# A change to a kernel

A Trainium2 kernel in raw Bass. Each change is traced through the code before it is run; then its result is given, and at the end why.

## The inputs

From the reference program:

~~~python
D_MODEL = 1024
BATCH = 1
SEQ = 128
DEPTH = 1
DEC_BATCH = 1
DEC_SEQ = 2048
PAST_LEN = 256
GRID_W = 64
MIX_POOL = D_MODEL // 2
POOL_WINDOWS = (2, 4, 8, 16)
N_POOL_GROUPS = len(POOL_WINDOWS)
POOL_GROUP_CH = MIX_POOL // N_POOL_GROUPS
SSD_INNER = D_MODEL - MIX_POOL
SSD_HEAD_DIM = 64
SSD_HEADS = SSD_INNER // SSD_HEAD_DIM
SSD_GROUPS = 2
SSD_STATE = 128
CONV_K = 5
CHUNK = 128
CONV_DIM = SSD_INNER + 2 * SSD_GROUPS * SSD_STATE
D_IN_PROJ = MIX_POOL + SSD_INNER + CONV_DIM + 2 * SSD_HEADS
N_EXPERTS = 16
EXPERT_FF = D_MODEL
CAPACITY_FACTOR = 2
N_MOD = 6
POS_BASE = 10000.0
EPS = 1e-6
kernel_name = 'hybrid_pool_ssd_ec_diffusion_step'
~~~

The reference program's inputs, by name, type and shape:

~~~text
x_prompt: float32 [1, 128, 1024]
x_sample: float32 [1, 2048, 1024]
state_ssm_fwd: float32 [1, 1, 8, 64, 128]
state_ssm_bwd: float32 [1, 1, 8, 64, 128]
c: float32 [1, 1024]
c_ctx: float32 [1024]
norm_mix_g: float32 [1, 1024]
w_ada: float32 [1, 1024, 6144]
b_ada: float32 [1, 6144]
w_in: float32 [1, 1024, 2064]
pool_w: float32 [1, 4, 128, 128]
pool_scale: float32 [1, 512]
conv_w: float32 [1, 5, 1024]
conv_b: float32 [1, 1024]
a_log_fwd: float32 [1, 8]
a_log_bwd: float32 [1, 8]
dt_bias_fwd: float32 [1, 8]
dt_bias_bwd: float32 [1, 8]
d_skip: float32 [1, 8]
ssm_norm_g: float32 [1, 512]
w_out: float32 [1, 1024, 1024]
norm_ffn_g: float32 [1, 1024]
w_router: float32 [1, 1024, 16]
w_gate: float32 [1, 16, 1024, 1024]
w_up: float32 [1, 16, 1024, 1024]
w_down: float32 [1, 16, 1024, 1024]
final_norm_g: float32 [1024]
~~~

## The kernel

This version passes the check below. Parts that the changes do not touch are left out, as marked.

~~~python
from contextlib import ExitStack
import numpy as np
import concourse.bass as bass
from concourse import mybir
F32 = mybir.dt.float32
F32R = mybir.dt.float32r
BF16 = mybir.dt.bfloat16
I32 = mybir.dt.int32
U32 = mybir.dt.uint32
ALU = mybir.AluOpType
ACT = mybir.ActivationFunctionType
AX_X = mybir.AxisListType.X
P = 128
D = 1024
KD = D // P
# ... lines 16 to 19 left out
MOD_T = 6 * KD
MIXC = 16
H, HD, NS = 8, 64, 128
HH = 2 * H
# ... lines 24 to 32 left out
C_LAT, C_CTX, G_MIX, G_FFN, G_FIN, G_SSM, S_POOL, B_CONV, W_CONV = 0, 8, 16, 24, 32, 40, 44, 48, 56
# ... lines 34 to 36 left out
SH_A, SC_A, G_A, SH_M, SC_M, G_M = (n * KD for n in range(6))
# ... lines 38 to 40 left out
def over_tiles(eng, count, tasks, lead=2):
    lag_most = max(lag for _, lag in tasks)
    lo = (lag_most + lead + 1) // 2 * 2
    hi = count // 2 * 2
    def step(t, b, j):
        for fn, lag in tasks:
            if isinstance(t, int) and not 0 <= t - lag < count:
# ... lines 48 to 50 left out
    if hi - lo < 4:
        lo = hi = count + lag_most
# ... lines 53 to 58 left out
    for t in range(hi, count + lag_most):
# ... lines 60 to 88 left out
class Kit:
# ... lines 90 to 94 left out
    def ps(self, name, shape, dt=F32):
# ... lines 96 to 99 left out
    def sems(self, name, n):
        return [self.sem(f"{name}{k}") for k in range(n)]
# ... lines 102 to 106 left out
    nc.clear_and_free_semaphores(Kit.used)
    nc.all_engine_barrier()
    Kit.used.clear()
# ... lines 110 to 115 stand in the diff
ROW_SLOT = (1, 0, 2, 3)
NSTART = 3
STRIP = 32
CHUNK_TILES = (3, 3, 3, 4, 4)
CHUNK_LAST = tuple(sum(CHUNK_TILES[:m + 1]) - 1 for m in range(5))
CHUNKS = [(P * (CHUNK_LAST[m] + 1 - n), P * n) for m, n in enumerate(CHUNK_TILES)]
NM = len(CHUNKS)
# ... lines 123 to 129 left out
STEADY = [("conv", t) for t in range(2, 8)] + [("pool", p) for p in POOLS] + [("z", n) for n in range(1, 4)]
NS_COL = len(STEADY)
# ... lines 132 to 144 left out
def early_group(m, q):
    return NM * 0 + 4 * m + q
def steady_group(j, m):
    return 4 * NM + NM * j + m
def bank_of(s):
    r = s - 4 * NM
    if 0 <= r < NM * Z_AT:
# ... lines 152 to 158 left out
def early_order():
    events, turned = [], NSTART
    for m in range(NM):
        while turned < NT and turned <= CHUNK_LAST[m] + (1 if m else 0):
            events.append(("turn", turned))
            turned += 1
        for q in range(4):
# ... lines 166 to 168 left out
            if m + 1 < NM and turned < NT and turned <= CHUNK_LAST[m + 1] + 1:
# ... lines 170 to 180 left out
def front(nc, g, io):
    with ExitStack() as ctx:
        k = Kit(nc, ctx, "front")
        bada, scond = k.sb("bada", [P, MOD_T]), k.sb("scond", [P, KD, STRIP])
        sel_dt = k.sb("sel_dt", [2 * HH, HH])
        stat = k.sb("stat", [P, 2, 4])
        sel = stat[:, :, 3]
# ... lines 188 to 198 stand in the diff
            whi.append(k.sb(f"whi{buf}", [P, KD, P], F32R))
            wraw.append(shared(f"wraw{buf}", [P, KD, P]))
            wlo.append(k.sb(f"wlo{buf}", [P, KD, P], F32R))
        dtraw = shared("dtraw", [P, KD, 2 * HH])
# ... lines 203 to 208 stand in the diff
            prow, pcol = ke.sb("prow", [P, 2, 512]), ke.sb("pcol", [P, 512])
            pack, packb = ke.sb("pack", [NCOL, P]), ke.sb("packb", [MOD_T, P])
            row, ones_row = ke.sb("row", [1, NROW]), ke.sb("ones_row", [1, P])
            wa_slots = ke.sb("wa", [P, NB_FIRST, KD, 512])
            mod_row = ke.sb("mod_row", [P, NB_FIRST, 512])
# ... lines 214 to 221 left out
        ht = shared("ht", [P, KD, T])
        hlo = k.sb("hlo", [P, KD, T], F32R)
        ps = k.ps("ps", [P, 8, 512])
# ... lines 225 to 231 stand in the diff
        def sems(*names):
            return [k.sem(n) for n in names]
        vectors_loaded, consts_made, ones_made, turned, cols_copied, cond_ready, sel_made = sems(
            "vectors_loaded", "consts_made", "ones_made", "turned", "cols_copied", "cond_ready", "sel_made")
        wa_loaded = k.sems("wa_loaded", NB_FIRST)
        block_done, block_copied, mod_turned, mod_chain = sems("block_done", "block_copied", "mod_turned", "mod_chain")
        x_loaded, pos_loaded, pcol_loaded = k.sems("x_loaded", 2), k.sems("pos_loaded", 2), k.sem("pcol_loaded")
        xs_stored = k.dma_sems("xs_stored", 2)
        row_added = k.sem("row_added")
        pos_added, ssq_done, std_done, rstd_done, xn_done, xt_done = sems(
            "pos_added", "ssq_done", "std_done", "rstd_done", "xn_done", "xt_done")
        ht_act, ht_dve, hi_done, lo_done = sems("ht_act", "ht_dve", "hi_done", "lo_done")
        dtw_loaded, w_loaded = k.sem("dtw_loaded"), k.sems("w_loaded", 3)
        whi_done, wlo_done = k.sems("whi_done", 4), k.sems("wlo_done", 4)
        macro_done, u_done, dt_turned, dt_copied = sems("macro_done", "u_done", "dt_turned", "dt_copied")
        z_stored = k.dma_sem("z_stored")
# ... lines 248 to 259 stand in the diff
        hb_stored = k.dma_sems("hb_stored", NB_H)
        g.back_stored = [(hb_stored[b], 16 * len(range(b, N_BACK + 1, NB_H))) for b in range(NB_H)]
        late_stored, z3_stored = k.dma_sem("late_stored"), k.dma_sem("z3_stored")
        w_in = io["w_in"][0].rearrange("(k p) n -> p k n", p=P)
        w_ada = io["w_ada"][0].rearrange("(k p) n -> p k n", p=P)
        mixed = io["mixed"]
        x_lat, x_ctx = io["x_sample"][0], io["x_prompt"][0]
        vecs = [
# ... lines 268 to 277 left out
            (row[:, 0:8], io["dt_bias_fwd"]), (row[:, 8:16], io["dt_bias_bwd"]),
            (row[:, 16:24], io["a_log_fwd"]), (row[:, 24:32], io["a_log_bwd"]),
# ... lines 280 to 286 stand in the diff
        def w_buffer(j):
            return j % 2
# ... lines 289 to 291 left out
        def _(sp):
# ... lines 293 to 328 left out
            sp.dma_start(dtraw[:, :, HH:2 * HH], w_in[:, :, 2048:2048 + HH]).then_inc(dtw_loaded, 16)
# ... lines 330 to 334 left out
            for i in range(4, NT):
                store_x(i - 2)
# ... lines 337 to 354 stand in the diff
                else:
                    sp.wait_ge(macro_done, steady_group(j - 1, 0))
# ... lines 357 to 360 left out
            def store_back(n):
                sp.dma_start(io["back"][n, :, :], hb[:, n % NB_H, :]).then_inc(hb_stored[n % NB_H], 16)
# ... lines 363 to 375 stand in the diff
            for n in range(NB_X):
                load_back(n)
            sp.wait_ge(st_copied, 1)
            store_back(0)
            for at in GAPS:
# ... lines 381 to 385 left out
                if at == (11, 0):
                    load_column(NS_COL - 1)
                if j == NS_COL - 1:
# ... lines 389 to 396 left out
        def _(pool):
            pool.memset(g.ident[:, :], 0.0).then_inc(ones_made, 1)
            pool.memset(g.ones[:, :], 1.0).then_inc(ones_made, 1)
            pool.memset(ones_row[:, :], 1.0).then_inc(ones_made, 1)
            pool.memset(g.eps[:, :], EPS).then_inc(ones_made, 1)
            pool.memset(scond[:, :, :], 0.0).then_inc(ones_made, 1)
# ... lines 403 to 405 left out
            pool.affine_select(out=g.tri_le[:, :], in_=g.ones[:, :], compare_op=ALU.is_ge, fill=0.0,
                               base=0, pattern=[[1, P]], channel_multiplier=-1).then_inc(consts_made, 1)
            pool.affine_select(out=g.tri_ge[:, :], in_=g.ones[:, :], compare_op=ALU.is_ge, fill=0.0,
# ... lines 409 to 429 left out
            def load_piece(x):
# ... lines 431 to 433 left out
                pool.dma_start(zst[:, 0:n], mixed[4, :, t0:t0 + n]).then_inc(z_back, 16)
            def store_piece(x):
# ... lines 436 to 442 stand in the diff
            store_piece(0)
            load_piece(1)
# ... lines 445 to 448 left out
            store("z", 2, 1, u, u_stored[1], (u_done, steady_group(Z_AT + 1, NM)))
# ... lines 450 to 455 left out
            g.mixed_stored = [(z_stored, 16 * (NM + 1)), (u_stored[0], 32), (z3_stored, 16 * (NM + 1)), (u_stored[1], 32),
                              (late_stored, 16 * NM)]
        @block.tensor
        def _(pe):
# ... lines 460 to 473 left out
            def group(s, m, buf):
# ... lines 475 to 479 left out
                if buf is None:
                    for kk in range(KD):
                        for q, h in enumerate((hhi, hlo)):
                            mm = pe.matmul(ps[0:2 * HH, out, 0:n], dtw[:, kk, :], h[:, kk, t0:t0 + n],
                                           start=(kk == 0 and q == 0), stop=(kk == KD - 1 and q == 1))
                else:
                    for kk in range(KD):
                        for q, (wt, h) in enumerate(((whi, hhi), (whi, hlo), (wlo, hhi))):
                            mm = pe.matmul(ps[:, out, 0:n], wt[buf][:, kk, :], h[:, kk, t0:t0 + n],
                                           start=(kk == 0 and q == 0), stop=(kk == KD - 1 and q == 2))
                mm.then_inc(macro_done, 1)
            def dt_turn(m):
                pe.wait_ge(sel_made, 2)
                pe.wait_ge(u_done, early_group(m, 0) + 1)
                for q in range(CHUNK_TILES[m]):
                    i = CHUNKS[m][0] // P + q
# ... lines 496 to 523 stand in the diff
            pe.transpose(ps_bada, packb[:, :], g.ident[0:MOD_T, 0:MOD_T]).then_inc(turned, 1)
            pe.matmul(ps_row, ones_row[:, :], row[:, :], start=True, stop=True).then_inc(turned, 1)
            def block_product(n):
                pe.wait_ge(wa_loaded[n], 16)
                for kk in range(KD):
                    strip = slice(STRIP * (kk % 4), STRIP * (kk % 4) + STRIP)
                    mm = pe.matmul(ps[strip, 4 + n, :], scond[:, kk, :], wa(n)[:, kk, :], start=(kk < 4), stop=(kk >= 4))
                mm.then_inc(block_done, 1)
# ... lines 532 to 540 left out
            keep_running(pe, g, ps[:, 7, 0:P], 24)
# ... lines 542 to 546 left out
            keep_running(pe, g, ps[:, 4, 0:P], 8)
            turn(2, 1)
            keep_running(pe, g, ps[:, 4, 0:P], 16)
            for what, *at in order:
                if what == "turn":
                    turn(at[0])
                elif what == "dt_turn":
# ... lines 554 to 563 left out
            def sums():
                pe.wait_ge(rate_chain, V_RATE)
                pe.matmul(ps_sums[0], g.tri_le[:, :], g.dec[:, :, 0:H], start=True, stop=True)
                pe.matmul(ps_sums[1], g.tri_ge[:, :], g.dec[:, :, H:HH], start=True, stop=True)
# ... lines 568 to 574 stand in the diff
            def turn_back(n):
                pe.wait_ge(xb_loaded[n % NB_X], 16 * (n // NB_X) + 16)
                if n >= 2:
                    pe.wait_ge(xw_done, n - 1)
                    pe.wait_ge(bt_done, n - 1)
                else:
                    pe.wait_ge(u_done, steady_group(Z_AT, 0))
                    pe.wait_ge(rate_act, A_DECAYS)
# ... lines 583 to 587 left out
            def back_state(n):
# ... lines 589 to 591 left out
                if n < 2:
                    pe.wait_ge(st_copied, 1)
                    pe.wait_ge(mod_added, NB - NB_FIRST)
                else:
                    pe.wait_ge(bh_done, n - 1)
                for a in range(2):
# ... lines 598 to 621 stand in the diff
                act.dma_start(wa(n), w_ada[:, :, 512 * n:512 * n + 512]).then_inc(wa_loaded[n], 16)
            act.wait_ge(turned, 3)
            act.activation(g.cols[:, :], ps_cols, ACT.Copy).then_inc(cols_copied, 1)
# ... lines 625 to 628 left out
            act.activation(scond[:, :, 0], g.cols[:, C_CTX:C_CTX + 8], ACT.Silu).then_inc(cond_ready, 1)
            act.activation(scond[:, :, 1], g.cols[:, C_LAT:C_LAT + 8], ACT.Silu).then_inc(cond_ready, 1)
# ... lines 631 to 643 left out
            def split_part(part, i):
# ... lines 645 to 649 left out
                for kk in range(4 * part, 4 * part + 2):
                    ins = act.activation(ht[:, kk, cols], ps_t[b][:, slot_in(i, kk), :], ACT.Identity,
                                         scale=g.scale_a[:, kk, v:v + 1], bias=g.mod[:, SH_A + kk, v:v + 1])
# ... lines 653 to 656 left out
            def split_x(i):
# ... lines 658 to 660 left out
                for kk in range(4):
                    ins = act.activation(ht[:, kk, cols], ps_t[b][:, kk, :], ACT.Identity,
                                         scale=g.scale_a[:, kk, v:v + 1], bias=g.mod[:, SH_A + kk, v:v + 1])
# ... lines 664 to 670 left out
            def copy_out(s, m, dst_u, func=ACT.Copy):
                act.wait_ge(macro_done, s + 1)
                for po, pn, uo in pieces(*CHUNKS[m]):
                    ins = act.activation(dst_u[:, uo:uo + pn], ps[:, bank_of(s), po:po + pn], func)
                ins.then_inc(u_done, 1)
            def early_out(m, q):
                s, n = early_group(m, q), CHUNKS[m][1]
                if q == 0:
                    if m:
                        act.wait_ge(z_stored, 16 * (m + 1))
                    act.wait_ge(macro_done, s + 1)
                    act.activation(zst[0:2 * HH, 0:n], ps[0:2 * HH, bank_of(s), 0:n], ACT.Copy).then_inc(u_done, 1)
                elif q == 3:
                    act.wait_ge(dt_turned, m + 1)
                    act.wait_ge(macro_done, s + 1)
                    act.activation(zst[:, 0:n], ps[:, bank_of(s), 0:n], ACT.Copy).then_inc(u_done, 1)
                    act.wait_ge(u_done, s + 1)
                    t0, at = CHUNKS[m][0], 0
                    for n1 in ((CTX, n - CTX) if m == 0 else (n,)):
                        act.dma_start(mixed[4, :, t0 + at:t0 + at + n1], zst[:, at:at + n1]).then_inc(z_stored, 16)
# ... lines 691 to 695 left out
            def block_out(n):
                act.wait_ge(block_done, BLOCKS.index(n) + 1)
                act.activation(mod_row[:, ROW_SLOT[n], :], ps[:, 4 + n, :], ACT.Copy).then_inc(block_copied, 1)
# ... lines 699 to 711 left out
            act.activation(dtw[:, :, 0:HH], dtraw[:, :, HH:2 * HH], ACT.Copy).then_inc(whi_done[3], 1)
# ... lines 713 to 718 left out
            for what, *at in order:
# ... lines 720 to 729 left out
                elif what == "product":
                    waiting.append(at)
            for group in waiting:
                if group == [NM - 1, 3]:
                    split_w(0, 2)
                early_out(*group)
            act.wait_ge(dt_turned, NM)
            act.activation(g.dt_raw[:, :, :].rearrange("p i h -> p (i h)"), ps_dt, ACT.Copy).then_inc(dt_copied, 1)
# ... lines 738 to 752 stand in the diff
                act.activation(g.dec[:, :, :], g.dec[:, :, :], ACT.Exp, scale=-1.0).then_inc(rate_act, 1)
            def rate_log():
                act.wait_ge(rate_chain, V_RATE)
                act.activation(g.nacum[:, :, :], g.dt_raw[:, :, :], ACT.Ln).then_inc(rate_act, 1)
            def rate_decays():
                act.wait_ge(rate_chain, V_SUMS)
                act.activation(g.wend[:, :, :], g.wend[:, :, :], ACT.Exp).then_inc(rate_act, 1)
                act.activation(g.dec[:, :, :], ps_tot, ACT.Exp).then_inc(rate_act, 1)
# ... lines 761 to 770 left out
            def z_piece(x):
                n = CHUNKS[x][1]
                act.wait_ge(z_back, 16 * x + 16)
                act.activation(zst[:, 0:n], zst[:, 0:n], ACT.Silu).then_inc(z_silu, 1)
            for j, (kind, n) in enumerate(STEADY):
                if j + 1 < NS_COL and j != LATE_W[0]:
# ... lines 777 to 783 left out
                elif j < POOL_AT + 2:
                    act.wait_ge(conv_done, j + 1)
                elif j < Z_AT + 2:
                    act.wait_ge(p_done, j - POOL_AT - 1)
                else:
# ... lines 789 to 796 stand in the diff
                        copy_b(x)
                    if (j, m) == LATE_W:
# ... lines 799 to 806 left out
                elif j == 1:
                    rate_log()
                elif j == 3:
                    rate_decays()
        @block.vector
        def _(dve):
            dve.wait_ge(consts_made, 1)
            dve.tensor_reduce(sel, g.ident[:, :].rearrange("p (s w) -> p w s", w=STRIP)[:, 0:2, :], AX_X, ALU.add
# ... lines 815 to 829 left out
            def modulate_part(part, i):
# ... lines 831 to 833 left out
                for kk in range(4 * part + 2, 4 * part + 4):
                    ins = dve.tensor_scalar(ht[:, kk, cols], ps_t[b][:, slot_in(i, kk), :], g.scale_a[:, kk, v:v + 1],
                                            g.mod[:, SH_A + kk, v:v + 1], ALU.mult, ALU.add)
# ... lines 837 to 842 left out
            def add_blocks(part):
                base = 4 * part
                dve.wait_ge(mod_turned, 2 * part + 2)
                for n in (part, 2 + part):
                    dve.tensor_tensor(g.mod[:, 4 * n:4 * n + 4, :], ps[:, 4 + n, 0:8].rearrange("p (m w) -> p m w", w=2),
# ... lines 848 to 851 left out
                dve.tensor_tensor(g.scale_a[:, kks, :], g.mod[:, SC_A + 4 * part:SC_A + 4 * part + 4, :], gains, ALU.mult
# ... lines 853 to 856 left out
            def modulate(i):
# ... lines 858 to 860 left out
                for kk in range(4, KD):
                    ins = dve.tensor_scalar(ht[:, kk, cols], ps_t[b][:, kk, :], g.scale_a[:, kk, v:v + 1],
                                            g.mod[:, SH_A + kk, v:v + 1], ALU.mult, ALU.add)
# ... lines 864 to 893 left out
            dve.tensor_tensor(dtw[:, :, HH:2 * HH], dtraw[:, :, HH:2 * HH], dtw[:, :, 0:HH].bitcast(F32),
# ... lines 895 to 912 left out
            def conv(t):
                b = t % 2
                chain.start(t)
                dve.wait_ge(u_done, early_group(NM - 1, 1 + t) + 1 if t < 2 else steady_group(t - 2, NM))
# ... lines 917 to 933 left out
            def pooling(x):
# ... lines 935 to 940 left out
                dve.wait_ge(u_done, steady_group(POOL_AT + x, NM))
# ... lines 942 to 948 left out
                while 2 * half < win:
# ... lines 950 to 959 left out
                for first, stride, e in ((U_CTX, U_LAT - U_CTX, 0), (U_CTX + CTX - 8, U_END - U_CTX - CTX, 8)):
                    inv = g.rows[:, R_EDGE + 16 * p + e:R_EDGE + 16 * p + e + 8]
                    for seq in range(2):
                        o = first + seq * stride
                        link(dve.tensor_tensor(out[:, o:o + 8], sums[:, o:o + 8], inv, ALU.mult))
# ... lines 965 to 974 stand in the diff
                ins.then_inc(rate_chain, 1)
                assert value in (None, rates[0])
                dve.wait_ge(rate_chain, rates[0])
            v, e, z2, poly, z = g.dt_raw, g.dec, g.nacum, g.v_acum, g.wend
            def rate_start():
                dve.wait_ge(dt_copied, 1)
# ... lines 981 to 984 left out
            def rate_softplus():
                dve.wait_ge(rate_act, A_EXP)
# ... lines 987 to 997 left out
            def rate_sums():
                dve.wait_ge(sums_done, 1)
                dve.wait_ge(rate_act, A_LN)
# ... lines 1001 to 1004 left out
            def rate_weights():
                dve.wait_ge(rate_act, A_DECAYS)
# ... lines 1007 to 1026 left out
            def scale_router():
                dve.wait_ge(mod_added, NB - NB_FIRST)
                gains = g.cols[:, G_FFN:G_FFN + 8].unsqueeze(2).broadcast_to([P, KD, 2])
                dve.tensor_tensor(g.scale_m[:, :, :], g.mod[:, SC_M:SC_M + 8, :], gains, ALU.mult).then_inc(mod_chain, 1)
# ... lines 1031 to 1035 left out
            split_w(1, 2)
            conv(1)
            rate_start()
# ... lines 1039 to 1046 stand in the diff
                    pooling(j - POOL_AT)
                if j == 0:
                    rate_softplus()
                elif j == 2:
                    rate_sums()
                elif j == 4:
# ... lines 1053 to 1055 left out
                for m in range(NM):
                    for x in BACK_STATES.get((j, m), ()):
                        carry(x)
                    for x in BACK_TURNS.get((j, m), ()):
# ... lines 1060 to 1076 left out
def prelude(nc, g, io):
    with ExitStack() as ctx:
# ... lines 1079 to 1083 left out
        ps_st, ps_w = k.ps("ps_st", [P, 512]), k.ps("ps_w", [P, 4, P])
        ps_a, ps_row = k.ps("ps_a", [P, 2, 512]), k.ps("ps_row", [P, 4, 512])
# ... lines 1086 to 1128 left out
        def _(pe):
            def row_part(x):
                w, half = x // 2, x % 2
                for kk in range(4):
                    at = G_A + 4 * half + kk
                    mm = pe.matmul(ps_row[:, x, P * kk:P * kk + P], g.mod[:, at:at + 1, w].broadcast_to([P, P]),
                                   g.ident[:, :], start=True, stop=True)
                mm.then_inc(row_done, 1)
            def turn_sums(q):
# ... lines 1138 to 1142 left out
                for i in range(4 * q, min(4 * q + 4, NT)):
                    mm = pe.matmul(ps_a[0:N3, q % 2, P * (i % 4):P * (i % 4) + P], stack[:, i, :], g.identb[:, :],
                                   start=True, stop=True)
                mm.then_inc(sums_turned, 1)
# ... lines 1147 to 1206 left out
def mixer(nc, g, io):
    with ExitStack() as ctx:
# ... lines 1209 to 1231 left out
        b0, b1, b2 = k.ps("b0", [P, 512]), k.ps("b1", [P, 512]), k.ps("b2", [P, 512])
        b34 = k.ps("b34", [P, 2, 512])
        b5 = k.ps("b5", [P, 512])
        b67 = k.ps("b67", [P, 2, 512])
# ... lines 1236 to 1243 left out
        hb_loaded = k.sems("hb_loaded", 2)
# ... lines 1245 to 1338 left out
        def _(pe):
            def decay_rows(i, quads):
                for q in quads:
# ... lines 1342 to 1348 left out
                    elif i:
# ... lines 1350 to 1428 left out
            def project(i, half):
# ... lines 1430 to 1433 left out
                elif half == 0:
# ... lines 1435 to 1445 left out
                elif i == END - 1:
                    pe.wait_ge(S["xa_done"], i)
                elif i:
# ... lines 1449 to 1460 left out
            def fold(f):
                if f == 0:
                    pe.wait_ge(g.wo_loaded[0], 32)
                elif f == 2:
                    pe.wait_ge(S["xt_done"], 1)
                elif f == 4:
                    pe.wait_ge(g.wo_loaded[1], 32)
                elif f == FOLDS:
                    pe.wait_ge(S["so_out"], 2)
                elif f == 7:
# ... lines 1471 to 1473 left out
            def sum_shift():
                pe.wait_ge(g.wr_loaded, 16)
                pe.wait_ge(S["resid_done"], SHIFT_AT - 1)
                for kk in range(KD):
                    ins = pe.matmul(shift_bank[0:2, 0:NE], g.mod[:, SH_M + kk, :], g.wr[:, kk, :],
# ... lines 1479 to 1487 left out
            def turn_rows(i, part):
# ... lines 1489 to 1492 left out
                elif i < END - 2:
# ... lines 1494 to 1502 left out
            def route(i):
# ... lines 1504 to 1513 left out
                for kk in range(KD):
                    s = STRIP * (kk % 4)
                    ins = pe.matmul(route_bank(i)[s:s + STRIP, 0:P], g.wrs[:, w, kk, :], h2t[:, kk, :], start=(kk < 4), stop=(kk >= 4))
# ... lines 1517 to 1580 left out
        def _(act):
# ... lines 1582 to 1619 left out
            def high(i):
# ... lines 1621 to 1630 left out
                elif i:
# ... lines 1632 to 1703 left out
        def _(dve):
# ... lines 1705 to 1827 left out
            link(dve.tensor_reduce(strips[:, :], g.ident[:, :].rearrange("p (s w) -> p w s", w=STRIP)[:, 0:NE, :], AX_X, ALU.add))
# ... lines 1829 to 1877 left out
NV = 5
# ... lines 1879 to 1890 left out
def selection(nc, g, io):
    assert CAP_C == 16
    with ExitStack() as ctx:
        k = Kit(nc, ctx, "selection")
        thr, after = k.sb("thr", [P, 1], I32), k.sb("after", [P, 1], I32)
# ... lines 1896 to 1916 left out
        gt, eq, sel = (k.sb(n, [P, NT, NE], BF16) for n in ("gt", "eq", "sel"))
# ... lines 1918 to 1920 left out
        ps_cnt = k.ps("ps_cnt", [P, NE])
        ps_rank = k.ps("ps_rank", [P, NT, NE])
        ps_row = k.ps("ps_row", [P, 2, D])
        ps_gt_bank = k.ps("ps_gt_bank", [P, 512])
# ... lines 1925 to 1927 left out
        gcond, gsel = k.sb("gcond", [P, KD, STRIP]), k.sb("gsel", [P, 2])
        gw_loaded = k.sem("gw_loaded")
        ps_aff = k.ps("ps_aff", [P, 3, P])
# ... lines 1931 to 1938 left out
        row_done, row_copied = k.sem("row_done"), k.sem("row_copied")
# ... lines 1940 to 1955 left out
        def _(sp):
            w_ada = io["w_ada"][0].rearrange("(k p) n -> p k n", p=P)
            for h in range(4):
                at = G_M * P + 512 * (h // 2)
                sp.dma_start(gw[:, h, :, :], w_ada[:, 4 * (h % 2):4 * (h % 2) + 4, at:at + 512]).then_inc(gw_loaded, 16)
# ... lines 1961 to 1965 left out
            sp.wait_ge(row_copied, STRIPS_OUT)
            sp.dma_start(gsum[STRIP_BIAS:STRIP_BIAS + 1, :, :], io["b_ada"][:, G_M * P:G_M * P + D].rearrange("o (b c) -> o b c", b=2)
                         ).then_inc(gw_loaded, 16)
        @block.gpsimd
        def _(pool):
# ... lines 1971 to 1984 left out
            pool.tensor_copy(ones_b[:, :], g.ones[:, :]).then_inc(made, 1)
# ... lines 1986 to 2000 left out
            gain_table(pool.tensor_copy(gcond[:, :, 0:2], g.mod[:, G_M:G_M + KD, :]), 2)
            gain_table(pool.tensor_tensor(gsel[:, :], g.ident[:, 0:2], g.ident[:, STRIP:STRIP + 2], ALU.add), 3)
            gain_table(pool.tensor_tensor(gsel[:, :], gsel[:, :], g.ident[:, 2 * STRIP:2 * STRIP + 2], ALU.add), 4)
            gain_table(pool.tensor_tensor(gsel[:, :], gsel[:, :], g.ident[:, 3 * STRIP:3 * STRIP + 2], ALU.add), 5)
# ... lines 2005 to 2038 left out
        def _(act):
# ... lines 2040 to 2047 left out
            def copy_strips(b):
                act.wait_ge(row_done, 2 + b + 1)
                act.activation(gsum[:, b, :], ps_strips[b], ACT.Copy).then_inc(row_copied, 1)
            def copy_gain(x, half, v):
                cols = slice(512 * half, 512 * half + 512)
                act.wait_ge(row_done, STRIPS_OUT + x)
                act.activation(g.gm_rows[:, v, cols], ps_row[:, 1 - v, cols], ACT.Copy).then_inc(row_copied, 1)
            def copy_final(half):
                cols = slice(512 * half, 512 * half + 512)
                act.wait_ge(row_done, half + 1)
                act.activation(g.fg[:, cols], ps_row[:, 0, cols], ACT.Copy).then_inc(row_copied, 1)
# ... lines 2059 to 2079 left out
        def _(pe):
# ... lines 2081 to 2088 left out
            def spread_final(half):
                for kk in range(4 * half, 4 * half + 4):
                    mm = pe.matmul(ps_row[:, 0, P * kk:P * kk + P], g.cols[:, G_FIN + kk:G_FIN + kk + 1].broadcast_to([P, P]),
                                   g.ident[:, :], start=True, stop=True)
                mm.then_inc(row_done, 1)
            def gain_half(h):
                b, part = h // 2, h % 2
                if part == 0:
                    pe.wait_ge(made, MADE + G_MADE)
                    pe.wait_ge(gw_loaded, GAIN_LOADED)
                    if b:
                        pe.wait_ge(row_copied, 2)
                for kk in range(4):
                    mm = pe.matmul(ps_strips[b][STRIP * kk:STRIP * kk + STRIP, :], gcond[:, 4 * part + kk, :], gw[:, h, kk, :],
                                   start=(part == 0), stop=(part == 1))
                if part:
                    mm.then_inc(row_done, 1)
            def gain_row(half, v):
                pe.wait_ge(row_copied, STRIPS_OUT)
# ... lines 2108 to 2119 left out
            def compact_context():
                pe.wait_ge(ctx_steps, C_HOT)
                hot = onehot_c[:, :, :].rearrange("p e c -> p (e c)")
                for h in range(2):
                    mm = pe.matmul(ps_got[:, h, :], hot[:, P * h:P * h + P], g.vals[:, 0, :, :].rearrange("p e v -> p (e v)"),
                                   start=True, stop=True)
                mm.then_inc(ctx_steps, 1)
# ... lines 2127 to 2144 left out
            def turn_back(dst, src):
                for h in range(2):
                    mm = pe.transpose(dst[:, P * h:P * h + P], src[:, P * h:P * h + P], g.ident[:, :])
                mm.then_inc(flags_turned, 1)
            pe.wait_ge(row_copied, STRIPS_OUT + len(GAIN_ROWS))
# ... lines 2150 to 2154 left out
            pe.matmul(ps_cnt[:, :], g.ones[:, :], over_e[:, :], start=True, stop=True).then_inc(sum_done, 1)
            for flags, ready, ranks in ((eq, eq_copied, ps_rank), (gt, gt_copied, ps_rank_gt)):
                pe.wait_ge(ready, 1)
                pe.matmul(ranks[:, lat, :], tri_b[:, :], flags[:, lat, :], start=True, stop=False, skip_group_check=True)
                for t in range(1, NT - 1):
                    mm = pe.matmul(ranks[:, t + 1:NT, :], ones_b[:, :],
                                   flags[:, t:t + 1, :].broadcast_to([P, NT - 1 - t, NE]), start=False, stop=True,
                                   skip_group_check=True)
                mm.then_inc(rank_done, 1)
# ... lines 2164 to 2166 left out
        def _(dve):
# ... lines 2168 to 2183 left out
            count = [0]
            def link(ins):
                count[0] += 1
                ins.then_inc(chain, 1)
                dve.wait_ge(chain, count[0])
# ... lines 2189 to 2277 left out
            link(dve.tensor_tensor(sel[:, lat, :], le[:, lat, :], gt[:, lat, :], ALU.add))
            dve.wait_ge(rank_done, 2)
            link(dve.scalar_tensor_tensor(rank[:, lat, :], ps_rank_gt[:, lat, :], FAR - 1.0, rank[:, lat, :], ALU.add, ALU.add))
            link(dve.scalar_tensor_tensor(g.pos[:, lat, :], sel[:, lat, :], -FAR, rank[:, lat, :], ALU.mult, ALU.add))
CH = 256
NCH = 12
RAW, RING = 3, 4
# ... lines 2285 to 2299 left out
def experts(nc, g, io):
    with ExitStack() as ctx:
# ... lines 2302 to 2503 left out
        def _(pe):
            def compact(e):
# ... lines 2506 to 2508 left out
                for t in range(NT - 1):
                    if first_tiles(e, 1):
                        pe.wait_ge(hot_done, t + 1)
                    mm = pe.matmul(ps_i[:, :, 0:NV], onehot[:, t, :], val_e[:, t, :, :], start=(t == 0), stop=(t == NT - 2))
                mm.then_inc(comp_done, 1)
# ... lines 2514 to 2536 left out
            def sum_context(half):
                pe.wait_ge(yt_done, LAST * 8 + 6 + half)
                for h in range(2):
                    pe.wait_ge(ctx_scaled, C_GATED + 2 * h + half + 1)
                    mm = pe.matmul(ps_r[:, 1 + half, :], token_c[:, h, :], gated[:, h, 512 * half:512 * half + 512],
                                   start=(h == 0), stop=(h == 1))
                mm.then_inc(ctx_turned, 1)
# ... lines 2544 to 2573 left out
            def product(dst, c, m, rhi, rlo, hidden_from=None, by_halves=False):
                cols = slice(P * m, P * m + P)
                for kk in range(KD):
# ... lines 2577 to 2580 left out
                    for q, (w, r) in enumerate(((whi, rhi), (whi, rlo), (wlo, rhi))):
                        mm = pe.matmul(dst, w[:, c % RING, kk, cols], r[:, kk, :], start=(kk == 0 and q == 0),
                                       stop=(kk == KD - 1 and q == 2))
                mm.then_inc(ring_done, 1)
# ... lines 2585 to 2649 left out
        def _(act):
# ... lines 2651 to 2657 left out
            def rows_in(e, kk):
                act.wait_ge(xin_done, e * 8 + (kk + 1))
                act.activation(xf[:, kk, :], ps_x[:, 0, 0:CAP_L], ACT.Identity,
                               scale=g.scale_m[:, kk, 1:2], bias=g.mod[:, SH_M + kk, 1:2]).then_inc(xf_act, 1)
            def start_rows(kk, a):
                act.wait_ge((ctx_turned, xin_done)[a], first_count(kk, a))
                act.activation(xf[:, kk, P * a:P * a + P], first_block(kk, a), ACT.Identity,
                               scale=g.scale_m[:, kk, 1:2], bias=g.mod[:, SH_M + kk, 1:2]).then_inc((ctx_scaled, xf_act)[a], 1)
            def context_in(kk):
                act.wait_ge(ctx_turned, kk + 1)
                act.activation(kept_c[:, kk, :, :].rearrange("p e c -> p (e c)"), start_bank(kk)[:, 0:NE * CAP_C], ACT.Identity,
                               scale=g.scale_m[:, kk, 0:1], bias=g.mod[:, SH_M + kk, 0:1]).then_inc(ctx_scaled, 1)
# ... lines 2670 to 2800 left out
        def _(dve):
# ... lines 2802 to 2864 left out
            def rows_in(e, kk):
                dve.wait_ge(xin_done, e * 8 + (kk + 1))
                dve.tensor_scalar(xf[:, kk, :], ps_x[:, 1, 0:CAP_L], g.scale_m[:, kk, 1:2],
                                  g.mod[:, SH_M + kk, 1:2], ALU.mult, ALU.add).then_inc(xf_dve, 1)
            def start_rows(kk, a):
                dve.wait_ge((ctx_turned, xin_done)[a], first_count(kk, a))
                dve.tensor_scalar(xf[:, kk, P * a:P * a + P], first_block(kk, a), g.scale_m[:, kk, 1:2],
                                  g.mod[:, SH_M + kk, 1:2], ALU.mult, ALU.add).then_inc((ctx_chain, xf_dve)[a], 1)
# ... lines 2873 to 3028 left out
def build(nc, io):
    Kit.used.clear()
    with ExitStack() as ctx:
# ... lines 3032 to 3035 left out
        g.ident, g.ones = k.sb("ident", [P, P]), k.sb("ones", [P, P])
        g.tri_le, g.tri_ge = k.sb("tri_le", [P, P]), k.sb("tri_ge", [P, P])
        g.cols, g.rows = k.sb("cols", [P, NCOL]), k.sb("rows", [P, NROW])
        g.mod = k.sb("mod", [P, MOD_T, 2])
# ... lines 3040 to 3047 left out
        with ExitStack() as part:
# ... lines 3049 to 3065 left out
            g.mz_loaded, g.mp_loaded, g.xs_loaded = (kk.sems(n, 2) for n in ("mz_loaded", "mp_loaded", "xs_loaded"))
            g.wo_loaded = kk.sems("wo_loaded", 3)
# ... lines 3068 to 3072 left out
        g.raw, g.w_loaded = k.sb("raw", [P, RAW, KD, CH]), k.sems("w_loaded", RAW)
# ... lines 3074 to 3115 left out
~~~

## The check

Each version is built for the chip and then run in the instruction-level simulator with its race detector on. The run must end, and the outputs must be finite and agree with the reference within bounds. A version can fail by a data race, a semaphore race, a deadlock, NaN or inf, wrong values, a read of memory that it has not written, or a refusal by the build. The simulator fills memory that was never written with NaN and refuses most reads of bytes that still belong to an earlier tile. The race detector takes semaphore waits and drains, with what follows from them, as order. Queue order serves between TensorE's matmuls and transposes, except in the row-tile case below; on another engine it does not order a compute instruction's write after an earlier compute instruction's read, whatever the distance. It also counts as data races, when nothing orders them, two engines on one PSUM bank and 32-partition quadrant, reads included; two matmuls from different row tiles of one tiling mode into one bank and quadrant; and two Pool instructions in which different Q7 cores both read or both write the same 16 partitions, the cores being counted from each operand's start partition. A wait on an engine's compute instruction covers its earlier compute instructions. Most reads of SBUF or PSUM bytes last written under another tensor's name are refused, padding included.

## Change 1, to the kernel above

~~~diff
--- before.py
+++ after.py
@@ -110,6 +110,9 @@
 def tile_cols(i):
     return bass.ds(i * P, P)
 NB, NB_FIRST = 10, 4
+MODC = 256
+NPIECE, NQ_BUF = 4, 4
+PIECES = {1: 3, 2: 5, 3: 6, 4: 6, 5: 6, 6: 6, 7: 4, 8: 6, 9: 6}
 NB_X, NB_H = 3, 3
 BLOCKS = (0, 2, 1, 3)
 BLOCK_SLOT = (0, 2, 1, 3)
@@ -188,11 +191,11 @@
         def shared(name, shape):
             with ExitStack() as short:
                 return Kit(nc, short, "shared").sb(name, shape)
-        whalf = None
+        wq = None
         whi, wraw, wlo = [], [], []
         for buf in range(3):
             if buf == 2:
-                whalf = shared("whalf", [P, KD // 2, 512])
+                wq = shared("wq", [P, NQ_BUF, KD // NPIECE, MODC])
                 with ExitStack() as short:
                     kb = Kit(nc, short, "back")
                     xw, bt, st = kb.sb("xw", [P, 2, 512]), kb.sb("bt", [P, 2, 256]), kb.sb("st", [P, 4, NS])
@@ -203,6 +206,8 @@
         dtw = k.sb("dtw", [P, KD, 2 * HH], F32R)
         u = k.sb("u", [P, 2, UW])
         zst = k.sb("zst", [P, 512])
+        macc = ([zst[:, MODC * v:MODC * v + MODC] for v in range(2)],
+                [b[:, :, :].rearrange("p k n -> p (k n)") for b in (scond, dtraw)])
         with ExitStack() as early:
             ke = Kit(nc, early, "early")
             xin, xn = ke.sb("xin", [P, 2, D]), ke.sb("xn", [P, 2, D])
@@ -225,7 +230,7 @@
         ps_t = [ps[:, 2 * b:2 * b + 2, :].rearrange("p a (k n) -> p (a k) n", n=P) for b in range(2)]
         ps_cols, ps_bada, ps_row = ps[:, 2, 0:NCOL], ps[:, 2, 128:128 + MOD_T], ps[:, 2, 256:256 + NROW]
         ps_dt = ps[:, 4, 0:NT * HH]
-        ps_block, ps_mod = ps[:, 4, :], ps[:, 3, 0:8].rearrange("p (m w) -> p m w", w=2)
+        ps_mod = [ps[:, b, 0:8].rearrange("p (m w) -> p m w", w=2) for b in (4, 3)]
         ps_sums = [ps[:, 1, o:o + NT * H].rearrange("p (i h) -> p i h", h=H) for o in (0, 256)]
         ps_tot = ps[:, 2, 0:NT * HH].rearrange("p (i h) -> p i h", h=HH)
         ps_x, ps_b, ps_s = ps[:, 1:3, :], (ps[:, 0, 0:256], ps[:, 5, 0:256]), ps[:, 3:5, :]
@@ -248,12 +253,12 @@
         pads_zero, conv_chain, conv_done, silu_done = sems("pads_zero", "conv_chain", "conv_done", "silu_done")
         acc_stored, u_stored = k.dma_sems("acc_stored", 2), k.dma_sems("u_stored", 2)
         pool_chain, p_done = sems("pool_chain", "p_done")
-        half_loaded, half_done, row_copied, row_turned, mod_added = sems(
-            "half_loaded", "half_done", "row_copied", "row_turned", "mod_added")
+        piece_loaded = k.sems("piece_loaded", NQ_BUF)
+        mod_ops, sums_made, mod_added = sems("mod_ops", "sums_made", "mod_added")
         z_back, z_silu = sems("z_back", "z_silu")
         rate_chain, rate_act, sums_done = sems("rate_chain", "rate_act", "sums_done")
         V_MAG, V_RATE, V_SUMS = 2, 18, 21
-        A_EXP, A_LN, A_DECAYS = 2, 3, 5
+        A_COND, A_EXP, A_LN, A_DECAYS = 1, 3, 4, 6
         st_loaded, st_turned, st_copied, xb_loaded = k.sem("st_loaded"), k.sem("st_turned"), k.sem("st_copied"), k.sems("xb_loaded", NB_X)
         xb_turned, xw_done, bt_done, bs_done, bh_chain, bh_done = sems(
             "xb_turned", "xw_done", "bt_done", "bs_done", "bh_chain", "bh_done")
@@ -280,7 +285,13 @@
             (row[:, 32:40], io["d_skip"]), (row[:, 40:104], io["edge_inv"]),
         ]
         order = early_order()
-        NHALF = 2 * (NB - NB_FIRST)
+        NUNIT = 2 * (NB - NB_FIRST)
+        def pieces_by(j):
+            return sum(PIECES.get(i, 0) for i in range(j + 1))
+        def sum_step(u):
+            return min(j for j in range(NS_COL) if pieces_by(j) >= NPIECE * (u + 1)) + 1
+        def cond_of(kk, v):
+            return g.mod[:, G_M + kk, v:v + 1]
         def wa(n):
             return wa_slots[:, BLOCK_SLOT[n], :, :]
         block = ctx.enter_context(nc.Block())
@@ -337,18 +348,18 @@
                 load_x(i)
             for i in range(NT - 2, NT):
                 store_x(i)
-            half = 0
-            def load_half():
-                nonlocal half
-                if half >= NHALF:
-                    return
-                if half:
-                    sp.wait_ge(half_done, half)
-                else:
-                    sp.wait_ge(macro_done, 4 * NM)
-                n, part = NB_FIRST + half // 2, half % 2
-                sp.dma_start(whalf[:, :, :], w_ada[:, 4 * part:4 * part + 4, 512 * n:512 * n + 512]).then_inc(half_loaded, 16)
-                half += 1
+            piece = 0
+            def load_pieces(count):
+                nonlocal piece
+                while piece < min(count, NPIECE * NUNIT):
+                    u, r, b = piece // NPIECE, piece % NPIECE, piece % NQ_BUF
+                    if piece >= NQ_BUF:
+                        sp.wait_ge(mod_ops, 4 * (piece - NQ_BUF + 1))
+                    else:
+                        sp.wait_ge(macro_done, 4 * NM)
+                    at = 512 * NB_FIRST + MODC * u
+                    sp.dma_start(wq[:, b, :, :], w_ada[:, 2 * r:2 * r + 2, at:at + MODC]).then_inc(piece_loaded[b], 16)
+                    piece += 1
             def load_column(j):
                 if j < 2:
                     sp.wait_ge(macro_done, early_group(NM - 1, 1 + j) + 1)
@@ -363,13 +374,11 @@
             for j in range(NS_COL - 1):
                 load_column(j)
                 if j == 1:
-                    load_half()
+                    load_pieces(NQ_BUF)
                 if j >= 2:
-                    load_half()
-                    load_half()
-            while half < NHALF:
-                load_half()
-            sp.wait_ge(half_done, NHALF)
+                    load_pieces(pieces_by(j - 1) + 1)
+            load_pieces(NPIECE * NUNIT)
+            sp.wait_ge(mod_ops, 2 * KD * NUNIT)
             sp.dma_start(st[:, :, :], io["state_ssm_bwd"][0, 0].rearrange("(a h) d n -> (h d) a n", a=4)).then_inc(st_loaded, 16)
             for b in range(2):
                 sp.wait_ge(acc_stored[b], 32 * 6)
@@ -436,7 +445,7 @@
                 t0, n = CHUNKS[x]
                 pool.wait_ge(z_silu, x + 1)
                 pool.dma_start(mixed[4, :, t0:t0 + n], zst[:, 0:n]).then_inc(late_stored, 16)
-            pool.wait_ge(row_turned, NB - NB_FIRST)
+            pool.wait_ge(sums_made, NUNIT)
             pool.wait_ge(z_stored, 16 * (NM + 1))
             load_piece(0)
             store("z", 1, 0, u, u_stored[0], (u_done, steady_group(Z_AT, NM)))
@@ -496,28 +505,20 @@
                     mm = pe.matmul(ps_dt[:, HH * i:HH * i + HH], zst[0:2 * HH, P * q:P * q + P], sel_dt[:, :],
                                    start=True, stop=True)
                 mm.then_inc(dt_turned, 1)
-            def mod_half(h):
-                pe.wait_ge(half_loaded, 16 * h + 16)
-                if h == 0:
-                    pe.wait_ge(dt_copied, 1)
-                elif h % 2 == 0:
-                    pe.wait_ge(row_copied, h // 2)
-                for kk in range(4):
-                    mm = pe.matmul(ps_block[STRIP * kk:STRIP * kk + STRIP, :], scond[:, 4 * (h % 2) + kk, :], whalf[:, kk, :],
-                                   start=(h % 2 == 0), stop=(h % 2 == 1))
-                mm.then_inc(half_done, 1)
+            def mod_sum(u):
+                pe.wait_ge(mod_ops, 2 * KD * (u + 1))
+                if u % 2 == 0 and u >= 4:
+                    pe.wait_ge(mod_added, u // 2 - 1)
+                for m in range(2):
+                    for v in range(2):
+                        mm = pe.matmul(ps_mod[u // 2 % 2][:, 2 * (u % 2) + m, v:v + 1], macc[u % 2][v][:, P * m:P * m + P], g.ones[:, 0:1],
+                                       start=True, stop=True)
+                mm.then_inc(sums_made, 1)
             def turn_block(n):
                 pe.wait_ge(block_copied, BLOCKS.index(n) + 1)
                 for m in range(4):
                     tr = pe.matmul(ps[:, 4 + n, 2 * m:2 * m + 2], mod_row[:, ROW_SLOT[n], P * m:P * m + P], sel, start=True, stop=True)
                 tr.then_inc(mod_turned, 1)
-            def turn_row(n):
-                pe.wait_ge(row_copied, n + 1)
-                if n:
-                    pe.wait_ge(mod_added, n)
-                for m in range(4):
-                    tr = pe.matmul(ps_mod[:, m, :], zst[:, P * m:P * m + P], sel, start=True, stop=True)
-                tr.then_inc(row_turned, 1)
             pe.wait_ge(vectors_loaded, 16 * len(vecs))
             pe.wait_ge(consts_made, 1)
             pe.transpose(ps_cols, pack[:, :], g.ident[0:NCOL, 0:NCOL]).then_inc(turned, 1)
@@ -568,7 +569,7 @@
                 pe.matmul(ps_tot, g.ones[:, :], g.dec[:, :, :], start=True, stop=True).then_inc(sums_done, 1)
             def turn_state():
                 pe.wait_ge(st_loaded, 16)
-                pe.wait_ge(row_copied, NB - NB_FIRST)
+                pe.wait_ge(mod_added, NB - NB_FIRST - 1)
                 for a in range(4):
                     ins = pe.transpose(ps_s[:, 1, P * a:P * a + P], st[:, a, :], g.ident[:, :])
                 ins.then_inc(st_turned, 1)
@@ -598,24 +599,22 @@
                     mm = pe.matmul(ps_s[:, b, 256 * a:256 * a + 256], bt[:, b, P * a:P * a + P],
                                    xw[:, b, 256 * a:256 * a + 256], start=True, stop=True)
                 mm.then_inc(bs_done, 1)
-            h = 0
             for j, (kind, n) in enumerate(STEADY):
                 pe.wait_ge(wlo_done[w_buffer(j)], w_count(j))
                 for m in range(NM):
                     group(steady_group(j, m), m, w_buffer(j))
                     if (j, m) == (3, 0):
                         sums()
+                    if m == 2:
+                        for x in range(NUNIT):
+                            if sum_step(x) == j:
+                                mod_sum(x)
                     if (j, m) == (10, 2):
                         turn_state()
                     for x in BACK_STATES.get((j, m), ()):
                         back_state(x)
                     for x in BACK_TURNS.get((j, m), ()):
                         turn_back(x)
-                    if m in (1, 3) and 1 <= j and h < NHALF:
-                        mod_half(h)
-                        h += 1
-                    if m == 2 and j >= 2 and j - 2 < NB - NB_FIRST:
-                        turn_row(j - 2)
         @block.scalar
         def _(act):
             for n in BLOCKS:
@@ -738,15 +737,8 @@
             def conv_silu(t):
                 act.wait_ge(conv_done, t + 1)
                 act.activation(acc[:, t % 2, U_CTX:U_END], acc[:, t % 2, U_CTX:U_END], ACT.Silu).then_inc(silu_done, 1)
-            def row_out(n):
-                act.wait_ge(half_done, 2 * n + 2)
-                if n:
-                    act.wait_ge(row_turned, n)
-                else:
-                    act.wait_ge(z_stored, 16 * (NM + 1))
-                act.activation(zst[:, :], ps_block, ACT.Copy).then_inc(row_copied, 1)
             def keep_cond():
-                act.activation(g.mod[:, G_M:G_M + KD, :], scond[:, :, 0:2], ACT.Copy)
+                act.activation(g.mod[:, G_M:G_M + KD, :], scond[:, :, 0:2], ACT.Copy).then_inc(rate_act, 1)
             def rate_exp():
                 act.activation(g.rows[:, R_ALOG:R_ALOG + HH], g.rows[:, R_ALOG:R_ALOG + HH], ACT.Exp).then_inc(rate_act, 1)
                 act.wait_ge(rate_chain, V_MAG)
@@ -789,8 +781,6 @@
                     act.wait_ge(u_stored[0], 32)
                 for m in range(NM):
                     copy_out(steady_group(j, m), m, u[:, j % 2, :], ACT.Silu if kind == "z" else ACT.Copy)
-                    if m == 3 and 1 <= j <= NB - NB_FIRST:
-                        row_out(j - 1)
                     if (j, m) == (10, 2):
                         copy_state()
                     for x in BACK_TURNS.get((j, m), ()):
@@ -965,10 +955,28 @@
                         link(dve.tensor_tensor(out[:, o:o + 8], out[:, o:o + 8], u[:, b, o:o + 8], ALU.subtract))
                 dve.nop().then_inc(p_done, 1)
             def add_mod(n):
-                dve.wait_ge(row_turned, n + 1)
+                dve.wait_ge(sums_made, 2 * n + 2)
                 at = 4 * (NB_FIRST + n)
-                dve.tensor_tensor(g.mod[:, at:at + 4, :], ps_mod[:, :, :],
+                dve.tensor_tensor(g.mod[:, at:at + 4, :], ps_mod[n % 2],
                                   bada[:, at:at + 4].unsqueeze(2).broadcast_to([P, 4, 2]), ALU.add).then_inc(mod_added, 1)
+            def multiply(x):
+                u, r, b = x // NPIECE, x % NPIECE, x % NQ_BUF
+                dve.wait_ge(piece_loaded[b], 16 * (x // NQ_BUF) + 16)
+                if x == 0:
+                    dve.wait_ge(z_stored, 16 * (NM + 1))
+                    dve.wait_ge(rate_act, A_COND)
+                if r == 0 and u >= 2:
+                    dve.wait_ge(sums_made, u - 1)
+                for half in range(2):
+                    kk = 2 * r + half
+                    for v in range(2):
+                        if kk == 0:
+                            ins = dve.tensor_scalar(macc[u % 2][v], wq[:, b, half, :], cond_of(kk, v), None, ALU.mult)
+                        else:
+                            dve.wait_ge(mod_ops, 4 * x + 2 * half + v - 1)
+                            ins = dve.scalar_tensor_tensor(macc[u % 2][v], wq[:, b, half, :], cond_of(kk, v), macc[u % 2][v],
+                                                           ALU.mult, ALU.add)
+                        ins.then_inc(mod_ops, 1)
             rates = [0]
             def rate(ins, value=None):
                 rates[0] += 1
@@ -1039,8 +1047,11 @@
             for j, (kind, n) in enumerate(STEADY):
                 if 1 <= j < NS_COL - 1 and j != LATE_W[0]:
                     split_w(w_buffer(j + 1), w_count(j + 1))
-                if 0 <= j - 2 < NB - NB_FIRST:
-                    add_mod(j - 2)
+                for x in range(NB - NB_FIRST):
+                    if sum_step(2 * x + 1) == j:
+                        add_mod(x)
+                for x in range(pieces_by(j - 1), pieces_by(j)):
+                    multiply(x)
                 if kind == "conv":
                     conv(n)
                 elif kind == "pool":
~~~

### Trace

1. Hunks in order.
 - Constants: `MODC`, `NPIECE`, `NQ_BUF`, `PIECES`.
 - `whalf` [P,4,512] becomes `wq` [P,4,2,256].
 - `macc`: two accumulators on `zst`, two on `scond` and `dtraw`.
 - `ps_block` is dropped; `ps_mod` becomes a pair in banks 4 and 3.
 - Semaphores `piece_loaded[4]`, `mod_ops`, `sums_made` replace the half and row ones; the `rate_act` thresholds shift by one.
 - Helpers `pieces_by`, `sum_step`, `cond_of`.
 - SP: `load_pieces`. Pool: waits on `sums_made`.
 - PE: `mod_sum` replaces `mod_half` and `turn_row`; `turn_state` waits for 5.
 - ACT: `row_out` goes; `keep_cond` increments `rate_act`.
 - DVE: `multiply`, and `add_mod` at new steps.

2. Sizes. `wq` is 4·2·256 = 2048 words, and `whalf` was 4·512 = 2048. `scond` flattened is 8·32 = 256 words and `dtraw` is 8·32 = 256, both equal to `MODC`. `zst` 512 gives two halves of 256. There is no growth.

3. Column arithmetic. Unit u loads from 2048 + 256u; the last, u=11, covers 4864 to 5120, which is `G_M * P`. Sum column m holds tile 16 + 2u + m. `add_mod(n)` writes 4·(4+n) onward with slot 2·(u%2)+m, the same tile. In `multiply`, `kk = 2 * r + half` matches `2 * r:2 * r + 2`. `cond_of(kk, v)` is the kept copy of `scond[:, kk, v]`. The matmul with a column of `g.ones` sums over partitions. The values agree.

4. Counts. `PIECES` sums 3+5+6+6+6+6+4+6+6 = 48 = 4·12. `pieces_by` for j=1..9 is 3, 8, 14, 20, 26, 32, 36, 42, 48. `sum_step` for u=0..11 is 3,3,4,5,5,6,7,7,8,9,10,10. `add_mod` runs at steps 3,5,6,7,9,10.

5. Is the accumulation on DVE ordered? The op with zero-based number k = 4x+2·half+v waits `mod_ops >= k - 1`, which is the completion of op k−2, the previous write of the same `macc[..][v]`. For x=0, half=1, v=0: k=2, wait 1, correct. For x=47, last op: k=191, wait 190, op 189 done. The Trainium skill's VectorE page says the per-op DRAIN does not make a same-engine read after write safe and names a semaphore as one cure; such a wait is there.

6. Is an accumulator overwritten too early? Unit u≥2 starts with `dve.wait_ge(sums_made, u - 1)`, so unit u−2 has been summed. PE reads only after `mod_ops >= 16(u+1)`. For u=0 and 1 the old contents matter. `zst`: x=0 waits `z_stored >= 16 * (NM + 1)`, all early stores; the `dt_turn` reads precede that because ACT waited `dt_turned` before its last copies. Closed.

7. `scond`, first overwritten at x=4: its readers are `block_product` and `keep_cond`. The former is covered by SP's `macro_done >= 4 * NM` before the first piece, then `piece_loaded`. The latter is covered by `A_COND` at x=0, provided `keep_cond` precedes `rate_exp`; its call is left out, though thresholds 1, 3, 4, 6 fit increments of 1, 2, 1, 2 in that order.

8. `dtraw` is allocated by `shared` and `dtw` follows at once with the same size, so they overlap. Does writing `dtraw` damage `dtw`? The only printed PE reader of `dtw` is the `buf is None` group, which is early, and `macro_done >= 4 * NM` ends it. DVE's own earlier read of `dtraw` precedes `wlo_done`, which should lie behind those groups. `kk == 0` rewrites all 256 words under the name `dtraw` before any read by that name. Closed.

9. `wq` reuse. Piece 4 goes to slot 0 after `mod_ops >= 4`, which is piece 0 finished; piece 47 waits 176, piece 43 finished. Each slot has its own semaphore, as the DMA page of the Trainium skill asks, and DVE consumed the slot before the reload. The `st` load, which shares these bytes, waits `mod_ops >= 192`. The first fill keeps the old `macro_done` guard over the third early weight buffer.

10. PSUM. Bank 4 serves even n and bank 3 odd n. Unit 4 waits `mod_added >= 1`, the read of n=0; unit 8 waits 3, n=2; unit 6 waits 2, n=1; unit 10 waits 4, n=3. All name the last reader of the same bank. `add_mod(n)` waits 2n+2, and the next writer of that bank waits for it, so DVE and PE never meet there. The dropped `dt_copied` wait for bank 4: DVE's `rate_start` waits it before any multiply, and PE waits `mod_ops`. `turn_state` writes `ps_s[:, 1]`, bank 4, whose last user is n=4; waiting 5 is right, since n=5 sits in bank 3. `back_state` for bank 3 waits 6. Every sum has `start=True, stop=True`, so `has_written` clearing harms nothing. Do steady groups use banks 3 or 4? `bank_of`'s list is left out; these were already side banks in steps 1 to 7, and `ps_s` takes them from step 10.

11. Deadlock, PE against DVE. At (3,2) PE needs `mod_ops` 16 and 32, made in DVE step 2. DVE step 3 then waits `sums_made` 2. At step 4 x=16 needs `sums_made` 3, from (4,2), which needs 48 ops, finished in step 3. Step 5: x=20 needs 4, x=24 needs 5, both from (5,2), which needs 80 ops, done in step 4. Step 8: x=40 needs 9, from (8,2), needing 144, done in step 7. Step 9: x=44 needs 10, from (9,2), needing 160, done in step 8. Step 10: `add_mod(5)` needs 12 from (10,2), needing 192, done in step 9. PE's groups at step j need the weights split at step j−1 and ACT copies that up to step 10 wait for older convolutions or poolings. No cycle.

12. SP. Before `load_column(j+1)` it must issue pieces below `pieces_by(j-1)+1`, the last waiting for piece `pieces_by(j-1)-4`. DVE has finished that in step j−1, before its split of column j+1 in step j. DVE step 2 needs pieces to 7, issued after `load_column(3)`, which needs PE's column 1 only. The last pieces follow `load_column(10)`, needing column 8. Closed.

13. Pool now waits `sums_made >= 12`, reached at (10,2) rather than about (7,2). It then loads `zst`, and ACT's `z_piece` waits `z_back`. If `z_piece(0)` came before column 10's copies there would be a cycle; the call is left out. The next Pool line already waits for the end of column 10 before the first piece is stored, which fits a late call. Likewise `scale_router` waits `mod_added` 6 on DVE itself, and that now comes at step 10; its call is also left out.

14. Operands. `tensor_scalar` with one [P,1] scalar, and `scalar_tensor_tensor` with two SBUF tensors, all starting in partition 0, fp32: no quadrant hazard. The PE output is 128 partitions by one fp32 column, within one bank. No illegal form is seen.

15. Weighing. No printed line gives a fault. The riskiest new access is DVE's write of `dtraw` over `dtw`, closed by `sp.wait_ge(macro_done, 4 * NM)` ahead of the pieces. What remains is the later completion at step 10 against the unseen `z_piece` and `scale_router` calls, which could only deadlock. The forecast is a pass.

Verdict before the run: it passes the check (chance of passing: 79 in 100).

### Result

The version passed the check. It also gave the right result on a Trainium2 chip.

## Why change 1 passed

A near version deadlocked:

~~~text
DeadlockException: Deadlock detected!
simulate(): machine quiescent with 10 timeline(s) still parked — deadlock:
  Core 0: PE waits for SP, SP waits for PE.
  The program has branches, so an instruction said to be still to come may never run.
  Core 0: PE is stuck at I-2735 (EventSemaphore, just before kernel.py:574): front_st_loaded (Sem172) is 0 and must be >= 16. SP I-338 (DMACopy, kernel.py:382) would add 16, but SP is stuck at it.
  Core 0: SP is stuck at I-338 (DMACopy, kernel.py:382): front_sums_made (Sem165) is 10 and must be >= 12. PE I-2745 (Matmult, kernel.py:514) would add 1, but comes 9 instructions after I-2735, where PE is stuck; 1 more instruction would add to it.
[cut]
~~~

From that version to this one:

~~~diff
--- before.py
+++ after.py
@@ -379,5 +379,5 @@
                     load_pieces(pieces_by(j - 1) + 1)
             load_pieces(NPIECE * NUNIT)
-            sp.wait_ge(sums_made, NUNIT)
+            sp.wait_ge(mod_ops, 2 * KD * NUNIT)
             sp.dma_start(st[:, :, :], io["state_ssm_bwd"][0, 0].rearrange("(a h) d n -> (h d) a n", a=4)).then_inc(st_loaded, 16)
             for b in range(2):
@@ -606,4 +606,8 @@
                     if (j, m) == (3, 0):
                         sums()
+                    if m == 2:
+                        for x in range(NUNIT):
+                            if sum_step(x) == j:
+                                mod_sum(x)
                     if (j, m) == (10, 2):
                         turn_state()
@@ -612,8 +616,4 @@
                     for x in BACK_TURNS.get((j, m), ()):
                         turn_back(x)
-                    if m == 2:
-                        for x in range(NUNIT):
-                            if sum_step(x) == j:
-                                mod_sum(x)
         @block.scalar
         def _(act):
~~~

PE issues in program order, so at (10,2) nothing after `turn_state()` can run until `pe.wait_ge(st_loaded, 16)` passes. The load that raises `st_loaded` must therefore not depend on a PE instruction placed after it.

The near version broke this: SP waited `sums_made` for `NUNIT` = 12 before the `st` load, while `mod_sum(10)` and `mod_sum(11)`, both of step 10, came after `turn_state()`. The message shows this cycle: `front_st_loaded` 0 of 16, `front_sums_made` 10 of 12, and the next PE increment 9 instructions behind the stuck wait.

This version changes both ends. SP waits `mod_ops` for 2·8·12 = 192, which DVE completes in step 9. Its last unit needs only `sums_made` 10, given at (9,2). On PE the sums now stand before `turn_state()`. By the code either edit alone would open this cycle (not run).

The weaker SP wait still protects the bytes: `st` takes over memory of `wq`, which only DVE reads, and 192 covers its last read. PE reads `macc`, not `wq`. `pe.wait_ge(mod_added, NB - NB_FIRST - 1)` = 5 frees bank 4, since block 5 uses bank 3. The deadlock comes from the message; the rest follows from the code.

The trace in hindsight. The forecast was right. Steps 9 and 10 hold what matters: the `st` load waits `mod_ops >= 192`, and 5 is the right `mod_added` count for bank 4. Step 11 recounts correctly for PE against DVE, but neither it nor step 12 follows `st_loaded` from SP into `turn_state()`, the loop that hung the near version. Step 15 names the `dtraw` write as riskiest instead.

Step 7 rested on the unseen call of `keep_cond`, step 10 on the unseen bank list of `bank_of`, and step 13 on the unseen calls of `z_piece` and `scale_router`. The pass settles all of these for the simulator, and the chip run also gave the right result.

To carry over. When work in an in-order PE stream is moved to later steps and another queue waits on its semaphore before a load, check that the increments needed stand before PE's own wait for that load, or that the load waits only on the engine that really reads the reused bytes and that this engine does not itself depend on a PE instruction placed after PE's wait.
